# A change to a kernel

A Trainium2 kernel in Tile. Each change is traced through the code before it is run; then its result is given, and at the end why.

## The inputs

From the reference program:

~~~python
D_MODEL = 2048
BATCH = 1
SEQ = 512
DEPTH = 2
CHUNK = 64
Q_BLOCK = 128
N_A = DEPTH // 2
N_B = DEPTH - N_A
RWKV_HEAD = 64
RWKV_HEADS = D_MODEL // RWKV_HEAD
DECAY_LORA = max(32, int(round(1.8 * D_MODEL ** 0.5 / 32)) * 32)
AAA_LORA = max(32, int(round(1.8 * D_MODEL ** 0.5 / 32)) * 32)
GN_EPS = 64e-5
DIFF_HEADS = D_MODEL // 256
DIFF_HEAD_DIM = D_MODEL // DIFF_HEADS // 2
SUBLN_EPS = 1e-5
DEEPNORM_ALPHA = (2.0 * DEPTH) ** 0.25
DEEPNORM_BETA = (8.0 * DEPTH) ** -0.25
LN_EPS = 1e-5
kernel_name = "yoco_rwkv7_diffattn_deepnorm"
_drawn_inputs = setup_inputs
def setup_inputs(seed: int = 0) -> dict:
    key = jax.random.key(seed)
    ks = jax.random.split(key, 32)
    C, H, N, dh = D_MODEL, RWKV_HEADS, RWKV_HEAD, DIFF_HEAD_DIM
    f32 = jnp.float32
    nrm = lambda k, shape, s: jax.random.normal(k, shape, f32) * s
    return {
        "x": jax.random.normal(ks[0], (BATCH, SEQ, C), f32),
        "a_mu_proj": jax.random.uniform(ks[1], (N_A, 4, C), f32),
        "a_mu_lora": jax.random.uniform(ks[2], (N_A, 2, C), f32),
        "a_w_in": nrm(ks[3], (N_A, 4, C, C), C ** -0.5),
        "a_w0": jax.random.uniform(ks[4], (N_A, C), f32, -6.0, 0.0),
        "a_w1": nrm(ks[5], (N_A, C, DECAY_LORA), C ** -0.5),
        "a_w2": nrm(ks[6], (N_A, DECAY_LORA, C), 0.1 * DECAY_LORA ** -0.5),
        "a_a0": nrm(ks[7], (N_A, C), 0.5),
        "a_a1": nrm(ks[8], (N_A, C, AAA_LORA), C ** -0.5),
        "a_a2": nrm(ks[9], (N_A, AAA_LORA, C), 0.3 * AAA_LORA ** -0.5),
        "a_k_k": 0.85 + nrm(ks[10], (N_A, C), 0.05),
        "a_k_a": 1.0 + nrm(ks[11], (N_A, C), 0.05),
        "a_r_k": -0.04 + nrm(ks[12], (N_A, H, N), 0.1),
        "a_gn_g": 1.0 + nrm(ks[13], (N_A, C), 0.05),
        "a_gn_b": nrm(ks[14], (N_A, C), 0.01),
        "a_w_out": nrm(ks[15], (N_A, C, C), C ** -0.5 * DEEPNORM_BETA),
        "w_k_shared": nrm(ks[16], (C, C), C ** -0.5),
        "w_v_shared": nrm(ks[17], (C, C), C ** -0.5),
        "b_w_qg": nrm(ks[18], (N_B, C, 2 * C), C ** -0.5),
        "b_lambda": nrm(ks[19], (N_B, 4, dh), 0.1),
        "b_subln_g": 1.0 + nrm(ks[20], (N_B, 2 * dh), 0.05),
        "b_w_out": nrm(ks[21], (N_B, C, C), C ** -0.5 * DEEPNORM_BETA),
        "ln_g": 1.0 + nrm(ks[22], (DEPTH, C), 0.05),
        "ln_b": nrm(ks[23], (DEPTH, C), 0.01),
    }
def setup_inputs(seed=0):
    import zlib
    import numpy as np
    out = dict(_drawn_inputs(seed))
    spreads = {}
    factors = {'a_mu_lora': 5.817,
     'a_w1': 8.0,
     'a_w2': 8.0,
     'a_a1': 2.852,
     'a_a2': 2.835,
     'a_k_k': 7.453,
     'a_k_a': 6.206,
     'a_gn_g': 6.546,
     'a_gn_b': 25.435,
     'b_lambda': 8.0,
     'b_subln_g': 8.0,
     'ln_b': 3.693}
    for name, (base, spread) in spreads.items():
        noise = np.random.default_rng([zlib.crc32(name.encode()), seed]).standard_normal(out[name].shape)
        drawn = base * np.exp(spread * noise) if base else spread * noise
        out[name] = __import__('jax').numpy.asarray(drawn.astype(out[name].dtype))
    for name, factor in factors.items():
        out[name] = (out[name] * factor).astype(out[name].dtype)
    return out
~~~

## The kernel

This version passes the check below.

~~~python
import math
from contextlib import ExitStack
import numpy as np
import concourse.bass as bass
import concourse.tile as tile
from concourse import mybir
from concourse._compat import with_exitstack
F32 = mybir.dt.float32
F32R = mybir.dt.float32r
I32 = mybir.dt.int32
AF = mybir.ActivationFunctionType
ALU = mybir.AluOpType
AX = mybir.AxisListType
PSUM = bass.MemoryType.PSUM
DRAM = bass.MemoryType.DRAM
P = 128
C = 2048
T = 512
NT = C // P
HALF = 8
L = 64
NCH = T // L
NPAIR = NT
GRP = 4
LORA = 96
K0 = math.exp(-0.5)
ALPHA = (2.0 * 2) ** 0.25
LN_EPS = 1e-5
GN_EPS = 64e-5
SUBLN_EPS = 1e-5
NH = 8
WL = 3
DH = 128
SCALE = DH ** -0.5
LAM_INIT = 0.8 - 0.6 * math.exp(-0.3 * 1)
RSQRT_SEED = float(0x5F1FFFF9)
RS_C = -0.703952253 * 0.375
C_ID, C_ONE, C_OB, C_CEN, C_LE, C_LT, C_HS, C_SC, C_DIST = 0, 128, 256, 384, 512, 576, 640, 642, 1154
N_DIST = 128 + 256 + 384 + 512
N_CONST = C_DIST + N_DIST
VECS = ["mu0", "mu1", "mu2", "mu3", "ml0", "ml1", "w0", "a0", "kk", "ka", "rk", "gg", "gb", "lg0", "lg1", "lb0", "lb1"]
def const_table():
    t = np.zeros((P, N_CONST), np.float32)
    i = np.arange(P)
    same = (i[:, None] // L == i[None, :] // L).astype(np.float32)
    t[:, C_ID:C_ID + P] = np.eye(P)
    t[:, C_ONE:C_ONE + P] = 1.0
    t[:, C_OB:C_OB + P] = same
    t[:, C_CEN:C_CEN + P] = np.eye(P) - same / L
    j = (i % L)[:, None]
    s = np.arange(L)[None, :]
    t[:, C_LE:C_LE + L] = j <= s
    t[:, C_LT:C_LT + L] = j < s
    t[:, C_HS] = i < L
    t[:, C_HS + 1] = i >= L
    t[:, C_SC:C_SC + T] = (np.arange(T) % L != 0)[None, :]
    o = C_DIST
    for b in range(4):
        n = (b + 1) * P
        tq = b * P + i[:, None]
        tk = np.arange(n)[None, :]
        d = np.abs(tq - tk).astype(np.float32)
        d[(tk // L) > (tq // L)] = 1e30
        t[:, o:o + n] = d
        o += n
    return t
class Fill:
    def __init__(self):
        self.t, self.jobs = 0, []
    def add(self, job, delay=0):
        self.jobs.append([self.t + delay, job])
    def tick(self):
        self.t += 1
        for j in list(self.jobs):
            if j[0] <= self.t:
                try:
                    j[0] = self.t + next(j[1])
                except StopIteration:
                    self.jobs.remove(j)
    def drain(self):
        while self.jobs:
            self.tick()
@with_exitstack
def trunk(ctx, tc, xT, wts, vecs, w1, a1, wa2, lamb, subg, consts, outT):
    nc = tc.nc
    V, S, G = nc.vector, nc.scalar, nc.gpsimd
    fill = Fill()
    def mm(*args, **kw):
        tc.keep_in_program_order(nc.tensor.matmul(*args, **kw))
    def transpose(*args):
        tc.keep_in_program_order(nc.tensor.transpose(*args))
    def dma(dst, src):
        tc.keep_in_program_order(nc.sync.dma_start(dst, src))
    def dma_x(dst, src):
        tc.keep_in_program_order(G.dma_start(dst, src))
    const = ctx.enter_context(tc.tile_pool(name="const", bufs=1))
    dram = ctx.enter_context(tc.tile_pool(name="dram", bufs=1, space=DRAM))
    wp = ctx.enter_context(tc.tile_pool(name="wp", bufs=2))
    xa = ctx.enter_context(tc.tile_pool(name="xa", bufs=NT))
    ps_mm = ctx.enter_context(tc.tile_pool(name="ps_mm", bufs=2, space=PSUM))
    cst = const.tile([P, C_SC], F32, name="cst")
    ident = cst[:, C_ID:C_ID + P]
    ones = cst[:, C_ONE:C_ONE + P]
    onesb = cst[:, C_OB:C_OB + P]
    cen = cst[:, C_CEN:C_CEN + P]
    m_le = cst[:, C_LE:C_LE + L]
    m_lt = cst[:, C_LT:C_LT + L]
    hsel = cst[:, C_HS:C_HS + 2]
    vec = const.tile([P, len(VECS), NT], F32, name="vec")
    dma(vec, vecs)
    def vcol(name, m):
        k = VECS.index(name)
        return vec[:, k, m:m + 1]
    omu = const.tile([P, 6, NT], F32, name="omu")
    V.tensor_scalar(omu, vec[:, 0:6], -1.0, 1.0, ALU.mult, ALU.add)
    der = const.tile([P, 4, NT], F32, name="der")
    V.tensor_scalar_mul(der[:, 0], vec[:, VECS.index("w0")], 0.5)
    V.tensor_scalar_mul(der[:, 1], vec[:, VECS.index("a0")], 0.5)
    V.tensor_scalar_mul(der[:, 2], vec[:, VECS.index("ka")], 0.5)
    V.tensor_scalar(der[:, 3], vec[:, VECS.index("ka")], -0.5, 1.0, ALU.mult, ALU.add)
    blocks = [(wts[f"in{i}"], m) for i in range(4) for m in range(NT)] + [(wts["oa"], m) for m in range(NT)]
    order = []
    for h in range(NH):
        order += [(h, kind, e) for kind in ("kvqg" if h < NH - 2 else "kvq") for e in range(2)]
    order += [(h, "g", e) for h in (NH - 2, NH - 1) for e in range(2)]
    blocks += [(wts[kind], 2 * h + e) for h, kind, e in order]
    blocks += [(wts["ob"], m) for m in range(NT)]
    paired = [i * NT for i in range(4)] + [5 * NT]
    QT = 4
    quarters = []
    for b in range(len(blocks)):
        if b in paired:
            quarters += [(b + e, q) for q in range(4) for e in range(2)]
        elif b - 1 not in paired:
            quarters += [(b, q) for q in range(4)]
    halves = [(b, q // 2) for b, q in quarters if q % 2 == 0]
    raws, wparts, place = {}, {}, {bq: i for i, bq in enumerate(quarters)}
    loaded = [0]
    def w_load():
        if loaded[0] < len(halves):
            b, hf = halves[loaded[0]]
            loaded[0] += 1
            w, m = blocks[b]
            raws[b, hf] = wp.tile([P, HALF, P], F32, tag="wraw", name="wraw", bufs=WL)
            dma(raws[b, hf], w[m, :, hf * HALF:(hf + 1) * HALF, :])
    def w_split(i):
        if i < len(quarters):
            b, q = quarters[i]
            k = q % 2 * QT
            raw = raws[b, q // 2][:, k:k + QT]
            hi = wp.tile([P, QT, P], F32R, tag="whi", name="whi", bufs=3)
            lo = wp.tile([P, QT, P], F32R, tag="wlo", name="wlo", bufs=3)
            S.copy(hi, raw)
            V.tensor_sub(lo, raw, hi.bitcast(F32))
            wparts[b, q] = (hi, lo)
            if q % 2:
                w_load()
    at = [0]
    def step(ps, b, kt, xparts):
        k = kt % QT
        if k == 0:
            w_split(place[b, kt // QT] + 2)
        hi, lo = wparts[b, kt // QT]
        xh, xl = xparts[kt]
        mm(ps, lhsT=hi[:, k, :], rhs=xh, start=(kt == 0), stop=False)
        mm(ps, lhsT=hi[:, k, :], rhs=xl, start=False, stop=False)
        mm(ps, lhsT=lo[:, k, :], rhs=xh, start=False, stop=(kt == NT - 1))
    def product(xparts, after=None):
        ps = ps_mm.tile([P, T], F32, tag="mm", name="mm")
        for kt in range(NT):
            step(ps, at[0], kt, xparts)
            if after is not None:
                after(kt)
            fill.tick()
        at[0] += 1
        return ps
    def products(xparts, n, begin, end, make=None, after=None):
        first = 0
        if at[0] in paired:
            pss = [ps_mm.tile([P, T], F32, tag="mm", name="mm") for _ in range(2)]
            for e in range(2):
                begin(e)
            for kt in range(NT + 1):
                if make is not None:
                    make()
                if kt < NT:
                    step(pss[0], at[0], kt, xparts)
                    fill.tick()
                if kt == NT - 1:
                    end(0, pss[0])
                if kt:
                    step(pss[1], at[0] + 1, kt - 1, xparts)
                    fill.tick()
            end(1, pss[1])
            at[0] += 2
            first = 2
        for p in range(first, n):
            begin(p)
            end(p, product(xparts, after if p == n - 1 else None))
    def split(src, pool):
        hi = pool.tile([P, T], F32R, tag="xh", name="xh")
        lo = pool.tile([P, T], F32R, tag="xl", name="xl")
        S.copy(hi, src)
        V.tensor_sub(lo, src, hi.bitcast(F32))
        return hi, lo
    def rsqrt(src, pool, shape, tag, bufs=2, act=False):
        def t(n):
            return pool.tile(shape, F32, tag=tag + n, name="nr" + n, bufs=bufs)
        def square(dst, y, scale):
            if act:
                S.activation(dst, y, AF.Square, scale=scale)
            else:
                V.scalar_tensor_tensor(dst, y, scale * scale, y, ALU.mult, ALU.mult)
        y, u = t("y"), t("u")
        V.tensor_scalar(y.bitcast(I32), src.bitcast(I32), -0.5, RSQRT_SEED, ALU.mult, ALU.add)
        square(u, y, 1.0)
        V.tensor_mul(u, u, src)
        V.scalar_tensor_tensor(y, u, -2.38924456, y, ALU.add, ALU.mult)
        square(u, y, 0.703952253)
        V.tensor_mul(u, u, src)
        V.scalar_tensor_tensor(u, u, -10.0 / 3.0, u, ALU.add, ALU.mult)
        V.scalar_tensor_tensor(y, u, 5.0, y, ALU.add, ALU.mult)
        return y
    def x_tile(m, first=False):
        xt = pm.tile([P, T + 1], F32, tag="xin", name="xin", bufs=3)
        (dma if first else dma_x)(xt, xT[m])
        return xt
    def mix(xt, i, m, on_pool):
        sc, mu = omu[:, i, m:m + 1], vec[:, i, m:m + 1]
        xp = xt[:, 0:T]
        t = pm.tile([P, T], F32, tag="xm", name="xm", bufs=3)
        S.mul(t, xt[:, 1:T + 1], sc)
        if on_pool:
            G.tensor_scalar(xp, xp, mu, 0.0, ALU.mult, ALU.add)
            G.tensor_add(t, t, xp)
        else:
            V.scalar_tensor_tensor(t, xp, mu, t, ALU.mult, ALU.add)
        return t
    class Mixed:
        def __init__(self, i):
            self.i, self.parts, self.x = i, [], []
        def make(self):
            m = len(self.parts)
            while len(self.x) < min(m + 4, NT):
                self.x.append(x_tile(len(self.x), self.i == 0 and len(self.x) < 3))
            lo = xa.tile([P, T], F32R, tag="xl", name="xl")
            hi = xa.tile([P, T], F32R, tag="xh", name="xh")
            raw = mix(self.x[m], self.i, m, m % 3 == 2)
            S.copy(hi, raw)
            V.tensor_sub(lo, raw, hi.bitcast(F32))
            self.parts.append((hi, lo))
        def early(self, kt):
            if kt % 2 == 0:
                self.make()
        def late(self):
            if len(self.parts) < NT:
                self.make()
    def dtile(name, shape):
        return dram.tile(shape, F32, name=name)
    def dtiles(name, shape):
        return [dtile(f"{name}{p}", shape) for p in range(NPAIR)]
    d_r, d_y = (dtiles(n, [P, T]) for n in ("d_r", "d_y"))
    d_ar = dtiles("d_ar", [P, 2, T])
    d_be = dtiles("d_be", [P, NCH, P])
    d_kz = dtiles("d_kz", [P, 2 * T + NCH])
    d_rb = dtiles("d_rb", [P, NCH, L])
    NSYS = GRP * 2 * NCH
    H2 = L // 2
    d_at = [dtile(f"d_at{g}", [NSYS, L, L]) for g in range(NPAIR // GRP)]
    d_x = [dtile(f"d_x{g}", [NSYS, L, L]) for g in range(NPAIR // GRP)]
    d_xt = [dtile(f"d_xt{g}", [NSYS, H2, H2]) for g in range(NPAIR // GRP)]
    lo_, hi_ = slice(0, L), slice(L, P)
    HEADS = ((0, lo_), (1, hi_))
    done = set()
    def until(*keys):
        while not all(k in done for k in keys):
            yield 1
    def ch(t):
        return t.rearrange("p (c t) -> p c t", t=L)
    def over(m, shape):
        return m.rearrange("p (o t) -> p o t", o=1).broadcast_to(shape)
    ctxM = ExitStack()
    pm = ctxM.enter_context(tc.tile_pool(name="pm", bufs=1))
    ctx1 = ExitStack()
    p1 = ctx1.enter_context(tc.tile_pool(name="p1", bufs=1))
    ps_b = [ctx1.enter_context(tc.tile_pool(name="ps_k", bufs=6, space=PSUM))]
    def big():
        return ps_b[0].tile([P, T], F32, tag="big", name="big")
    h_w = p1.tile([LORA, T], F32, name="h_w")
    h_a = p1.tile([LORA, T], F32, name="h_a")
    scm = p1.tile([P, T], F32, name="scm")
    ctx0 = ExitStack()
    p0 = ctx0.enter_context(tc.tile_pool(name="p0", bufs=1, side="right"))
    w2t = {}
    def load_w2(p):
        w2s = p1.tile([LORA, 2, P], F32, tag="w2s", name="w2s", bufs=2)
        dma(w2s, wa2[:, :, p * P:(p + 1) * P])
        w2t[p] = w2s
    def low_rank():
        w1s = p0.tile([P, NT, LORA], F32, name="w1s")
        a1s = p0.tile([P, NT, LORA], F32, name="a1s")
        dma(w1s, w1)
        dma(a1s, a1)
        dma(scm, consts[:, C_SC:C_SC + T])
        yield 4
        ps_w = big()
        ps_a = big()
        for m in range(NT):
            xt = x_tile(m)
            yield 4
            tw = mix(xt, 4, m, False)
            ta = mix(xt, 5, m, True)
            yield 5
            mm(ps_w[:LORA], lhsT=w1s[:, m, :], rhs=tw, start=(m == 0), stop=(m == NT - 1))
            yield 1
            mm(ps_a[:LORA], lhsT=a1s[:, m, :], rhs=ta, start=(m == 0), stop=(m == NT - 1))
        S.activation(h_w, ps_w[:LORA], AF.Tanh)
        S.copy(h_a, ps_a[:LORA])
        done.add("lora")
    def store_r(p, rs):
        yield 3
        dma(d_r[p], rs)
        done.add(("r", p))
    for j in range(WL):
        if j == 2:
            dma(cst, consts[:, :C_SC])
        w_load()
        if j == 0:
            xr = Mixed(0)
            xr.make()
    w_split(0)
    w_split(1)
    xr.make()
    xr.make()
    xk = Mixed(1)
    fill.add(low_rank(), 34)
    def begin_r(p):
        if p == NPAIR - 2:
            load_w2(0)
    def end_r(p, ps):
        rs = p0.tile([P, T], F32, tag="rs", name="rs", bufs=2)
        S.copy(rs, ps)
        fill.add(store_r(p, rs))
    products(xr.parts, NPAIR, begin_r, end_r, xr.late, xk.early)
    while "lora" not in done or ("r", NPAIR - 1) not in done:
        fill.tick()
    ctx0.close()
    ctxI = ExitStack()
    inv = ctxI.enter_context(tc.tile_pool(name="inv", bufs=1, side="right"))
    bda = inv.tile([P, 4, P], F32, name="bda")
    bdx2 = inv.tile([P, 4, P], F32, name="bdx2")
    G.memset(bda, 0.0)
    G.memset(bdx2, 0.0)
    bd1 = [p1.tile([P, NCH, P], F32, name=f"bd1{i}") for i in range(2)]
    for t_ in bd1:
        G.memset(t_, 0.0)
    def t1(name, bufs=1):
        return p1.tile([P, T], F32, tag=name, name=name, bufs=bufs)
    pre = {}
    def decay(p):
        rt = t1("rt", 2)
        dma(rt, d_r[p])
        w2s = w2t.pop(p)
        yield 2
        if p + 1 < NPAIR:
            load_w2(p + 1)
        pw = big()
        mm(pw, lhsT=w2s[:, 0], rhs=h_w, start=True, stop=True)
        sg = t1("sg")
        S.activation(sg, pw, AF.Tanh, scale=0.5, bias=der[:, 0, p:p + 1])
        V.tensor_scalar(sg, sg, 0.5, 0.5, ALU.mult, ALU.add)
        cs = t1("cs")
        V.tensor_tensor_scan(cs, scm, sg, 0.0, ALU.mult, ALU.add)
        gx = p1.tile([P, NCH, L + 1], F32, tag="gx", name="gx", bufs=2)
        G.memset(gx[:, :, 0:1], 1.0)
        S.activation(gx[:, :, 1:L + 1], ch(cs), AF.Exp, scale=-K0)
        gi = t1("gi", 2)
        S.activation(gi, cs, AF.Exp, scale=K0)
        yield 3
        pa = big()
        mm(pa, lhsT=w2s[:, 1], rhs=h_a, start=True, stop=True)
        ta = t1("ta", 2)
        S.activation(ta, pa, AF.Tanh, scale=0.5, bias=der[:, 1, p:p + 1])
        kp = t1("kp", 2)
        S.activation(kp, ta, AF.Identity, scale=der[:, 2, p:p + 1], bias=der[:, 3, p:p + 1])
        AR = p1.tile([P, 2, T], F32, tag="AR1", name="AR1", bufs=2)
        V.tensor_mul(ch(AR[:, 1]), ch(rt), gx[:, :, 1:L + 1])
        kz = p1.tile([P, 2 * T + NCH], F32, tag="kz", name="kz", bufs=2)
        V.tensor_copy(kz[:, 2 * T:], gx[:, :, L:L + 1].rearrange("p c o -> p (c o)"))
        pre[p] = (rt, gx, gi, ta, kp, AR, kz)
    def phase1(p, ks):
        rt, gx, gi, ta, kp, AR, kz = pre.pop(p)
        sq = t1("sq")
        S.activation(sq, ks, AF.Square, scale=vcol("kk", p))
        V.tensor_mul(kp, ks, kp)
        yield 2
        pn = big()
        for b in range(4):
            mm(pn[:, 2 * b:2 * b + 2], lhsT=sq[:, b * P:(b + 1) * P], rhs=hsel, start=True, stop=True)
        nv = p1.tile([P, 8], F32, tag="nv", name="nv", bufs=2)
        V.tensor_scalar_max(nv, pn[:, 0:8], 1e-24)
        rn = rsqrt(nv, p1, [P, 8], "n8")
        rb = p1.tile([P, 8, L], F32, tag="rb", name="rb")
        S.mul(rb, rn.rearrange("p (b o) -> p b o", o=1).broadcast_to([P, 8, L]), RS_C)
        V.scalar_tensor_tensor(kz[:, T:2 * T], rt, vcol("rk", p), kp, ALU.mult, ALU.mult)
        yield 5
        bd = bd1[p % 2]
        pi = big()
        for b in range(4):
            mm(pi[:, b * P:(b + 1) * P], lhsT=rb[:, 2 * b:2 * b + 2, :].rearrange("p a b -> p (a b)"), rhs=ident,
               start=True, stop=True)
        kk = t1("kkn")
        V.scalar_tensor_tensor(kk, ks, vcol("kk", p), pi, ALU.mult, ALU.mult)
        V.tensor_mul(ch(AR[:, 0]), ch(kk), gx[:, :, 0:L])
        V.scalar_tensor_tensor(kk, ta, 1.0, kk, ALU.add, ALU.mult)
        for h, r in HEADS:
            V.scalar_tensor_tensor(bd[r, :, h * L:(h + 1) * L], ch(kk[r]), 0.5, ch(gi[r]), ALU.mult, ALU.mult)
        yield 5
        V.tensor_mul(kz[:, 0:T], kp, gi)
        dma(d_ar[p], AR)
        yield 1
        ab = p1.tile([P, 2, NCH, L], F32, tag="ab", name="ab", bufs=2)
        for q in range(2):
            cq = slice(q * 4, q * 4 + 4)
            pab = big()
            for i in range(4):
                c = q * 4 + i
                mm(pab[:, i * P:(i + 1) * P], lhsT=bd[:, c, :], rhs=AR[:, :, c * L:(c + 1) * L], start=True, stop=True)
            pv = pab.rearrange("p (c two t) -> p c two t", two=2, t=L)
            S.copy(ab[:, 0, cq], pv[:, :, 0])
            V.tensor_tensor(ab[:, 1, cq], pv[:, :, 1], over(m_le, [P, 4, L]), ALU.mult)
            yield 2
        dma(d_kz[p], kz)
        dma(d_be[p], bd)
        yield 3
        dma(d_rb[p], ab[:, 1])
        g, pl = p // GRP, p % GRP
        for h, r in HEADS:
            s0 = (pl * 2 + h) * NCH
            dma(d_at[g][s0:s0 + NCH].rearrange("c j t -> j c t"), ab[r, 0])
        done.add(("p1", p))
    NS = 4
    def solve(g):
        yield from until(("p1", g * GRP + GRP - 1))
        yield 6
        z = inv.tile([P, H2, H2], F32, tag="z", name="z")
        at_ = inv.tile([P, H2, H2], F32, tag="at", name="at")
        for b in range(2):
            q = slice(b * H2, (b + 1) * H2)
            dma(at_[b * NSYS:(b + 1) * NSYS], d_at[g][:, q, q])
        G.memset(z, 0.0)
        G.memset(z.rearrange("p i c -> p (i c)")[:, 0::H2 + 1], 1.0)
        yield 6
        E = G
        for j in range(H2 - 1):
            n = j + 1
            ni = H2 - 1 - j
            tm = inv.tile([P, 256], F32, tag="tm", name="tm")
            tv = tm[:, 0:ni * n].rearrange("p (i c) -> p i c", c=n)
            E.tensor_tensor(tv, z[:, j:j + 1, 0:n].broadcast_to([P, ni, n]),
                            at_[:, j, j + 1:H2].rearrange("p (i o) -> p i o", o=1).broadcast_to([P, ni, n]), ALU.mult)
            E.tensor_tensor(z[:, j + 1:H2, 0:n], z[:, j + 1:H2, 0:n], tv, ALU.subtract)
            yield 2
        zt = inv.tile([P, H2, H2], F32, tag="at", name="zt")
        V.tensor_copy(zt[NSYS:P], z[NSYS:P].rearrange("p i c -> p c i"))
        yield 8
        for b in range(2):
            q = slice(b * H2, (b + 1) * H2)
            dma(d_x[g][:, q, q], z[b * NSYS:(b + 1) * NSYS])
        dma(d_xt[g], zt[NSYS:P])
        done.add(("inv", g))
    def join(g):
        yield from until(("inv", g))
        yield 6
        def sets(ap):
            return ap.rearrange("(e s) j t -> s j e t", s=4)
        for pl in range(GRP):
            sy = slice(pl * 16, pl * 16 + 16)
            x1r = inv.tile([P, NS, H2], F32, tag="x1r", name="x1r")
            for s4 in range(4):
                r = slice(s4 * H2, (s4 + 1) * H2)
                dma(bda[r, :, r], sets(d_at[g][sy, 0:H2, H2:L])[s4])
                dma(bdx2[r, :, r], sets(d_xt[g][sy])[s4])
                dma(x1r[r], sets(d_x[g][sy, 0:H2, 0:H2])[s4])
            yield 10
            pw = big()
            for e in range(NS):
                mm(pw[:, e * H2:(e + 1) * H2], lhsT=bda[:, e, :], rhs=x1r[:, e, :], start=True, stop=True)
            wv = inv.tile([P, NS, H2], F32, tag="wv", name="wv")
            S.copy(wv, pw[:, 0:NS * H2].rearrange("p (e c) -> p e c", c=H2))
            yield 2
            px = big()
            for e in range(NS):
                mm(px[:, e * H2:(e + 1) * H2], lhsT=bdx2[:, e, :], rhs=wv[:, e, :], start=True, stop=True)
            xv = inv.tile([P, NS, H2], F32, tag="xv", name="xv")
            S.mul(xv, px[:, 0:NS * H2].rearrange("p (e c) -> p e c", c=H2), -1.0)
            yield 3
            for s4 in range(4):
                dma(sets(d_x[g][sy, H2:L, 0:H2])[s4], xv[s4 * H2:(s4 + 1) * H2])
            done.add(("x", g * GRP + pl))
        done.add(("solve", g))
    def each_group(f):
        for g in range(NPAIR // GRP):
            yield from f(g)
    fill.add(each_group(solve))
    fill.add(each_group(join))
    xv_ = Mixed(2)
    def begin_k(p):
        fill.add(decay(p), (8, 16, 9)[p] if p < 3 else 0)
    def end_k(p, ps):
        ks = t1("ks", 2)
        S.copy(ks, ps)
        fill.add(phase1(p, ks))
    products(xk.parts, NPAIR, begin_k, end_k, xk.late, xv_.early)
    ctx2 = ExitStack()
    p2 = None
    fixed, vts, lds, sts = {}, {}, {}, {}
    def open_p2():
        nonlocal p2, ps_u, ps_y
        ctx1.close()
        p2 = ctx2.enter_context(tc.tile_pool(name="p2", bufs=2, reuse_waits="tile"))
        ps_b[0] = ctx2.enter_context(tc.tile_pool(name="ps_b", bufs=3, space=PSUM))
        ps_u = ctx2.enter_context(tc.tile_pool(name="ps_u", bufs=2, space=PSUM))
        ps_y = ctx2.enter_context(tc.tile_pool(name="ps_y", bufs=1, space=PSUM))
        for nm in ("K", "X"):
            fixed[nm] = p2.tile([P, NCH, P], F32, name=f"bd{nm}", bufs=1)
            G.memset(fixed[nm], 0.0)
        for i in range(2):
            fixed[i] = p2.tile([P, 2, NCH, P], F32, name=f"qs{i}", bufs=1)
            G.memset(fixed[i], 0.0)
    ps_u = ps_y = None
    def load_b(p):
        yield from until(("p1", p))
        B = p2.tile([P, NCH, P], F32, tag="B", name="B", bufs=1)
        dma(B, d_be[p])
        lds[p] = [B]
    def load_k(p):
        for h, r in HEADS:
            dma(fixed["K"][r, :, (1 - h) * L:(2 - h) * L], ch(d_kz[p][r, 0:T]))
        yield 0
    def load_ar(p):
        AR = p2.tile([P, 2, T], F32, tag="AR", name="AR", bufs=1)
        dma(AR, d_ar[p])
        lds[p].append(AR)
        done.add(("ar", p))
        yield 0
    def load_x(p):
        yield from until(("x", p))
        X = fixed["X"]
        g, pl = p // GRP, p % GRP
        R = p2.tile([P, NCH, 2, L], F32, tag="R", name="R", bufs=1)
        bz = p2.tile([P, T], F32, tag="bz", name="bz", bufs=1)
        gls = p2.tile([P, NCH], F32, tag="gls", name="gls", bufs=3)
        dma(R[:, :, 1, :], d_rb[p])
        dma(bz, d_kz[p][:, T:2 * T])
        dma(gls, d_kz[p][:, 2 * T:])
        for h, r in HEADS:
            s0 = (pl * 2 + h) * NCH
            m_ = h * L + H2
            dma(X[h * L:m_, :, h * L:m_], d_x[g][s0:s0 + NCH, 0:H2, 0:H2].rearrange("c i e -> i c e"))
            dma(X[m_:(h + 1) * L, :, h * L:(h + 1) * L], d_x[g][s0:s0 + NCH, H2:L].rearrange("c i e -> i c e"))
        sts[p] = dict(R=R, bz=bz, gls=gls)
        done.add(("ldx", p))
    def start_loads(p, delay=0):
        for f in (load_b, load_ar, load_x, load_k):
            fill.add(f(p), delay)
    def phase2(p):
        yield from until(("v", p), ("ar", p), ("ldx", p))
        if p >= 2:
            yield from until(("chain", p - 2))
        (B, AR), vt, st = lds.pop(p), vts.pop(p), sts[p]
        R = st["R"]
        K, X, Q = fixed["K"], fixed["X"], fixed[p % 2]
        LAR = p2.tile([P, 2, 2, NCH, L], F32, tag="LAR", name="LAR")
        W = p2.tile([P, 2, NCH, 2, L], F32, tag="W", name="W")
        for h, r in HEADS:
            dma(LAR[r, h], d_ar[p][r].rearrange("p w (c t) -> p w c t", t=L))
        G.memset(W[lo_, 0, 0, 0], 0.0)
        G.memset(W[hi_, 1, 0, 0], 0.0)
        more = p + 1 < NPAIR
        for q in range(2):
            cq = slice(q * 4, q * 4 + 4)
            pt = big()
            for i in range(4):
                transpose(pt[:, i * P:(i + 1) * P], B[:, q * 4 + i, :], ident)
            ptv = pt.rearrange("p (c t) -> p c t", t=P)
            S.copy(R[lo_, cq, 0], ptv[lo_, :, 0:L])
            S.copy(R[hi_, cq, 0], ptv[hi_, :, L:P])
            yield 1
        if more:
            fill.add(load_b(p + 1), 3)
        for q in range(2):
            cq = slice(q * 4, q * 4 + 4)
            pk = big()
            for i in range(4):
                c = q * 4 + i
                mm(pk[:, i * P:(i + 1) * P], lhsT=K[:, c, :], rhs=AR[:, :, c * L:(c + 1) * L], start=True, stop=True)
            pkv = pk.rearrange("p (c two t) -> p c two t", two=2, t=L)
            for h, r in ((0, hi_), (1, lo_)):
                for w, msk in ((0, m_lt), (1, m_le)):
                    V.tensor_tensor(LAR[r, h, w, cq], pkv[r, :, w], over(msk[r], [L, 4, L]), ALU.mult)
            yield 2
        if more:
            fill.add(load_ar(p + 1), 3)
        pt = big()
        for c in range(NCH):
            cs = slice(c * L, (c + 1) * L)
            for h, r in ((0, hi_), (1, lo_)):
                mm(pt[r, cs], lhsT=vt[:, cs], rhs=cen[:, h * L:(h + 1) * L], start=True, stop=True)
            if c % 4 == 3:
                cq = slice(c - 3, c + 1)
                ptv = pt.rearrange("p (c o t) -> p c o t", t=L, o=1)[:, cq]
                S.copy(W[hi_, 0, cq], ptv[hi_].broadcast_to([L, 4, 2, L]))
                S.copy(W[lo_, 1, cq], ptv[lo_].broadcast_to([L, 4, 2, L]))
                yield 1
        for q in range(2):
            cq = slice(q * 4, q * 4 + 4)
            pt = big()
            for i in range(4):
                transpose(pt[:, i * P:(i + 1) * P], K[:, q * 4 + i, :], ident)
            ptv = pt.rearrange("p (c t) -> p c t", t=P)
            S.copy(Q[hi_, 0, cq, 0:L], ptv[hi_, :, 0:L])
            S.copy(Q[lo_, 1, cq, 0:L], ptv[lo_, :, L:P])
            yield 1
        if more:
            fill.add(load_k(p + 1), 3)
        for q in range(2):
            cq = slice(q * 4, q * 4 + 4)
            px = big()
            for i in range(4):
                c = q * 4 + i
                mm(px[:, i * P:(i + 1) * P], lhsT=X[:, c, :], rhs=R[:, c].rearrange("p a t -> p (a t)"), start=True, stop=True)
            pxv = px.rearrange("p (c t) -> p c t", t=P)
            S.mul(Q[lo_, 0, cq], pxv[lo_], -1.0)
            S.mul(Q[hi_, 1, cq], pxv[hi_], -1.0)
            yield 1 + (q == 0)
        pb_ = big()
        mm(pb_, lhsT=onesb, rhs=st["bz"], start=True, stop=True)
        bv = p2.tile([P, T], F32, tag="bv", name="bv")
        V.tensor_mul(bv, vt, pb_)
        if more:
            fill.add(load_x(p + 1), 3)
        st.update(W=W, Q=Q, bv=bv, LAR=LAR)
        yield 1
        done.add(("p2", p))
    def phases2():
        yield 8
        for p in range(NPAIR):
            yield from phase2(p)
    def chains():
        for p in range(NPAIR):
            yield from until(("p2", p))
            yield from chain(p)
            fill.add(post(p), 1)
    def chain(p):
        st = sts[p]
        W, LAR, Q, gls = st["W"], st["LAR"], st["Q"], st["gls"]
        py = ps_y.tile([P, T], F32, tag="y", name="y")
        for c in range(NCH):
            pu = ps_u.tile([P, T], F32, tag="u", name="u")
            for h, r in HEADS:
                mm(pu[r, 0:L], lhsT=LAR[:, h, 0, c], rhs=W[:, h, c, 0], start=True, stop=True)
            with tc.high_priority():
                S.copy(W[lo_, 0, c, 1], pu[lo_, 0:L])
                V.tensor_copy(W[hi_, 1, c, 1], pu[hi_, 0:L])
            cs = slice(c * L, (c + 1) * L)
            gl = gls[:, c:c + 1]
            if c + 1 < NCH:
                nl = p2.tile([P, L], F32, tag="nl", name="nl")
                for h, r in HEADS:
                    G.tensor_scalar(nl[r], W[r, h, c, 0], gl[r], 0.0, ALU.mult, ALU.add)
            yield 1
            if c + 1 < NCH:
                pm_ = ps_u.tile([P, T], F32, tag="u", name="u")
                for h, r in HEADS:
                    mm(pm_[r, 0:L], lhsT=Q[:, h, c, 0:L], rhs=W[:, h, c, 1], start=True, stop=True)
                with tc.high_priority():
                    for h, r in HEADS:
                        V.scalar_tensor_tensor(W[r, h, c + 1, 0], pm_[r, 0:L], gl[r], nl[r], ALU.mult, ALU.add)
            for h, r in HEADS:
                mm(py[r, cs], lhsT=W[:, h, c, 0], rhs=LAR[:, h, 1, c], start=True, stop=False)
                mm(py[r, cs], lhsT=W[:, h, c, 1], rhs=Q[:, h, c, L:P], start=False, stop=True)
            yield 1
        ys = p2.tile([P, T], F32, tag="ys", name="ys", bufs=1)
        S.copy(ys, py)
        st["ys"] = ys
        y2 = p2.tile([P, T], F32, tag="y2", name="y2", bufs=1)
        S.activation(y2, py, AF.Square)
        st["y2"] = y2
        done.add(("chain", p))
    def post(p):
        st = sts.pop(p)
        ys, y2, bv = st["ys"], st["y2"], st["bv"]
        yield 1
        pv = big()
        mm(pv, lhsT=onesb, rhs=y2, start=True, stop=True)
        V.tensor_scalar(y2, pv, 1.0 / L, GN_EPS, ALU.mult, ALU.add)
        rs = rsqrt(y2, p2, [P, T], "ng", 1, True)
        V.scalar_tensor_tensor(ys, ys, RS_C, rs, ALU.mult, ALU.mult)
        V.scalar_tensor_tensor(bv, ys, vcol("gg", p), bv, ALU.mult, ALU.add)
        yield 10
        dma(d_y[p], bv)
        done.add(("y", p))
    xg = Mixed(3)
    def begin_v(p):
        if p == 2:
            while ("p1", NPAIR - 1) not in done:
                fill.tick()
            open_p2()
            start_loads(0)
            fill.add(phases2())
            fill.add(chains())
    def end_v(p, ps):
        vts[p] = pm.tile([P, T], F32, tag="vt", name="vt", bufs=3)
        S.copy(vts[p], ps)
        done.add(("v", p))
    products(xv_.parts, NPAIR, begin_v, end_v, xv_.late, xg.early)
    while ("solve", NPAIR // GRP - 1) not in done:
        fill.tick()
    ctxI.close()
    ctxG = ExitStack()
    pg = ctxG.enter_context(tc.tile_pool(name="pg", bufs=2, side="right", reuse_waits="tile"))
    xb = None
    ths, oparts = {}, []
    def gates():
        for p in range(NPAIR):
            yield from until("xb", ("th", p))
            th = ths.pop(p)
            y = pg.tile([P, T], F32, tag="yl", name="yl")
            dma(y, d_y[p])
            yield 3
            V.scalar_tensor_tensor(y, y, vcol("gb", p), th, ALU.add, ALU.mult)
            hi = xb.tile([P, T], F32R, tag="xh", name="xh")
            lo = xb.tile([P, T], F32R, tag="xl", name="xl")
            S.mul(hi, y, 0.5)
            V.scalar_tensor_tensor(lo, y, 0.5, hi.bitcast(F32), ALU.mult, ALU.subtract)
            oparts.append((hi, lo))
            yield 1
    fill.add(gates())
    GL = 4
    def begin_g(p):
        nonlocal xb
        if p == GL:
            while ("y", NPAIR - 1) not in done:
                fill.tick()
            ctx2.close()
            ctxM.close()
            xb = ctx.enter_context(tc.tile_pool(name="xb", bufs=NT, reuse_waits="tile"))
            done.add("xb")
    def end_g(p, ps):
        th = pg.tile([P, T], F32, tag="th", name="th", bufs=GL + 1)
        S.activation(th, ps, AF.Tanh, scale=0.5)
        V.scalar_tensor_tensor(th, th, 1.0, ps, ALU.add, ALU.mult)
        ths[p] = th
        done.add(("th", p))
    products(xg.parts, NPAIR, begin_g, end_g, xg.late)
    fill.drain()
    ctxG.close()
    class Norm:
        def __init__(self, pool, psum):
            self.pool, self.psum, self.z, self.d_sb = pool, psum, [], None
        def t(self, tag, bufs=1):
            return self.pool.tile([P, T], F32, tag=tag, name=tag, bufs=bufs)
        def add(self, zt, m):
            if m == 0:
                pss = self.psum.tile([P, T], F32, tag="st", name="st")
                mm(pss, lhsT=ones, rhs=zt, start=True, stop=True)
                self.s = self.t("lns")
                S.mul(self.s, pss, 1.0 / P)
                V.tensor_sub(zt, zt, self.s)
                self.a1, self.a2 = zt, self.t("lna2")
                S.activation(self.a2, zt, AF.Square)
            elif m < NT - 1:
                q = self.t("lnq", 2)
                S.activation(q, zt, AF.Square)
                if m == 1:
                    a1 = self.t("lna1")
                    G.tensor_add(a1, self.a1, zt)
                    self.a1 = a1
                else:
                    G.tensor_add(self.a1, self.a1, zt)
                V.tensor_add(self.a2, self.a2, q)
            self.z.append(zt)
        def finish(self):
            last = self.z[-1]
            sq = self.t("lnq", 2)
            S.activation(sq, last, AF.Square)
            pt = self.psum.tile([P, T], F32, tag="st", name="st")
            for i, src in enumerate((self.a1, self.a2, last, sq)):
                for b in range(4):
                    mm(pt[:, i * 4 + b:i * 4 + b + 1], lhsT=src[:, b * P:(b + 1) * P], rhs=ones[:, 0:1],
                       start=True, stop=True)
            def c(n):
                return self.pool.tile([P, 4], F32, tag="lc" + n, name="lc" + n, bufs=1)
            mean, var, sq4 = c("m"), c("v"), c("s")
            V.tensor_scalar_mul(mean, pt[:, 0:4], 1.0 / C)
            V.tensor_scalar(var, pt[:, 4:8], 1.0 / C, LN_EPS, ALU.mult, ALU.add)
            V.scalar_tensor_tensor(mean, pt[:, 8:12], 1.0 / C, mean, ALU.mult, ALU.add)
            V.scalar_tensor_tensor(var, pt[:, 12:16], 1.0 / C, var, ALU.mult, ALU.add)
            V.tensor_mul(sq4, mean, mean)
            V.tensor_sub(var, var, sq4)
            q = rsqrt(var, self.pool, [P, 4], "nl", 1)
            V.scalar_tensor_tensor(mean, mean, RS_C, q, ALU.mult, ALU.mult)
            out = []
            for i, src in enumerate((q, mean)):
                wide = self.t(f"lw{i}")
                v3 = wide.rearrange("p (b t) -> p b t", t=P)
                b3 = src.rearrange("p (b o) -> p b o", o=1).broadcast_to([P, 4, P])
                if i == 0:
                    V.tensor_scalar_mul(v3, b3, RS_C)
                else:
                    S.copy(v3, b3)
                po = self.psum.tile([P, T], F32, tag=f"so{i}", name="so", bufs=1)
                for b in range(4):
                    mm(po[:, b * P:(b + 1) * P], lhsT=wide[:, b * P:(b + 1) * P], rhs=ident, start=True, stop=True)
                out.append(po)
            self.q, self.d = out
        def apply(self, out, z, bias, gain, ngain, on_pool):
            if on_pool:
                if self.d_sb is None:
                    self.d_sb = self.t("lnd")
                    S.copy(self.d_sb, self.d)
                V.tensor_mul(out, z, self.q)
                G.tensor_sub(out, out, self.d_sb)
                S.activation(out, out, AF.Identity, scale=gain, bias=bias)
            else:
                e = self.t("lne", 4)
                S.activation(e, self.d, AF.Identity, scale=ngain, bias=bias)
                V.tensor_mul(out, z, self.q)
                V.scalar_tensor_tensor(out, out, gain, e, ALU.mult, ALU.add)
    ctxL = ExitStack()
    pl_ = ctxL.enter_context(tc.tile_pool(name="pl", bufs=2, reuse_waits="tile"))
    ps_l = ctxL.enter_context(tc.tile_pool(name="ps_l", bufs=2, space=PSUM))
    ln = Norm(pl_, ps_l)
    lt = const.tile([P, 4], F32, name="lt")
    dma(lt, lamb)
    sgt = const.tile([P, 2], F32, name="sgt")
    dma(sgt, subg)
    nlam = const.tile([P, 1], F32, name="nlam")
    def lam():
        V.tensor_scalar_mul(sgt, sgt, 0.5 * (1.0 - LAM_INIT) * RS_C)
        lp = const.tile([P, 2], F32, name="lp")
        V.tensor_mul(lp[:, 0:1], lt[:, 0:1], lt[:, 1:2])
        V.tensor_mul(lp[:, 1:2], lt[:, 2:3], lt[:, 3:4])
        yield 8
        plm = ps_l.tile([P, T], F32, tag="st", name="st")
        mm(plm[:, 0:2], lhsT=ones, rhs=lp, start=True, stop=True)
        S.activation(lp, plm[:, 0:2], AF.Exp)
        V.tensor_sub(nlam, lp[:, 1:2], lp[:, 0:1])
        V.tensor_scalar_add(nlam, nlam, -LAM_INIT)
    fill.add(lam(), 32)
    ngain = const.tile([P, 2, NT], F32, name="ngain")
    k = VECS.index("lg0")
    V.tensor_scalar_mul(ngain, vec[:, k:k + 2], -1.0)
    def resid1(m):
        xt = pl_.tile([P, T], F32, tag="xin", name="xin", bufs=3)
        dma_x(xt, xT[m][:, 1:T + 1])
        yield 6
        if m:
            S.mul(xt, xt, ALPHA)
            G.tensor_sub(xt, xt, ln.s)
        res[m] = xt
    res = {}
    def end_oa(m, ps):
        zf = xa.tile([P, T], F32, tag="xl", name="zt")
        if m == 0:
            V.scalar_tensor_tensor(zf, res[m], ALPHA, ps, ALU.mult, ALU.add)
        else:
            V.tensor_add(zf, res[m], ps)
        ln.add(zf, m)
    products(oparts, NT, lambda m: fill.add(resid1(m), 2), end_oa)
    ln.finish()
    x1 = []
    for m in range(NT):
        t = pl_.tile([P, T], F32, tag="x1t", name="x1t", bufs=6)
        ln.apply(t, ln.z[m], vcol("lb0", m), vcol("lg0", m), ngain[:, 0, m:m + 1], m > 0)
        x1.append(split(t, xa))
    ctxL.close()
    ctxB = ExitStack()
    pb = ctxB.enter_context(tc.tile_pool(name="pb", bufs=2, reuse_waits="tile"))
    ps_s = ctxB.enter_context(tc.tile_pool(name="ps_s", bufs=2, space=PSUM))
    ps_t = ctxB.enter_context(tc.tile_pool(name="ps_t", bufs=2, space=PSUM))
    ps_o = ctxB.enter_context(tc.tile_pool(name="ps_o", bufs=2, space=PSUM))
    dist = pb.tile([P, N_DIST], F32, name="dist", bufs=1)
    dma(dist, consts[:, C_DIST:C_DIST + N_DIST])
    heads = {}
    oparts2 = []
    def attention(h):
        hd = heads[h]
        bias = dist
        ratio = 2.0 ** (-8.0 / NH)
        G.tensor_scalar_mul(bias, dist, -ratio if h == 0 else ratio)
        osb = pb.tile([P, 4, 2 * DH], F32, tag="osb", name="osb", bufs=2)
        ssq = pb.tile([P, 4], F32, tag="ssq", name="ssq")
        vtm = pb.tile([P, 4, 2, P], F32, tag="vtm", name="vtm", bufs=1)
        yield 2
        for e in range(2):
            pt = ps_t.tile([P, T], F32, tag="t", name="t")
            for b in range(4):
                transpose(pt[:, b * P:(b + 1) * P], hd["v"][e][:, b * P:(b + 1) * P], ident)
            S.copy(vtm[:, :, e, :], pt.rearrange("p (b t) -> p b t", t=P))
            yield 1
        done.add(("vtm", h))
        def block(b, off):
            n = (b + 1) * P
            pj, zj = [], []
            for j in range(2):
                pss = ps_s.tile([P, T], F32, tag="s", name="s")
                mm(pss[:, :n], lhsT=hd["q"][j][:, b * P:(b + 1) * P], rhs=hd["k"][j][:, :n], start=True, stop=True)
                sc = pb.tile([P, T], F32, tag=f"sc{j}", name="sc")
                V.scalar_tensor_tensor(sc[:, :n], pss[:, :n], SCALE, bias[:, off:off + n], ALU.mult, ALU.add)
                mx = pb.tile([P, 1], F32, tag="mx", name="mx")
                V.tensor_reduce(mx, sc[:, :n], axis=AX.X, op=ALU.max, negate=True)
                zz = pb.tile([P, 1], F32, tag=f"zz{j}", name="zz")
                S.activation(sc[:, :n], sc[:, :n], AF.Exp, bias=mx, accum_out=zz)
                V.reciprocal(zz, zz)
                pj.append(sc)
                zj.append(zz)
                yield 2
            V.tensor_mul(zj[1], zj[1], nlam)
            V.tensor_scalar_mul(pj[1][:, :n], pj[1][:, :n], zj[1])
            V.scalar_tensor_tensor(pj[0][:, :n], pj[0][:, :n], zj[0], pj[1][:, :n], ALU.mult, ALU.add)
            yield 8
            pt = ps_t.tile([P, T], F32, tag="t", name="t")
            for e in range(b + 1):
                transpose(pt[:, e * P:(e + 1) * P], pj[0][:, e * P:(e + 1) * P], ident)
            at_ = pb.tile([P, T], F32, tag="at", name="at", bufs=1)
            S.copy(at_[:, :n], pt[:, :n])
            yield 3
            po = ps_o.tile([P, T], F32, tag="o", name="o")
            for e in range(b + 1):
                mm(po[:, 0:2 * DH], lhsT=at_[:, e * P:(e + 1) * P], rhs=vtm[:, e].rearrange("p a d -> p (a d)"),
                   start=(e == 0), stop=(e == b))
            S.copy(osb[:, b, :], po[:, 0:2 * DH])
            S.activation(pj[1][:, 0:2 * DH], po[:, 0:2 * DH], AF.Square, accum_out=ssq[:, b:b + 1])
            done.add(("blk", h, b))
        off = 0
        for b in range(4):
            fill.add(block(b, off))
            off += (b + 1) * P
            yield 8
        yield from until(*[("blk", h, b) for b in range(4)])
        V.tensor_scalar(ssq, ssq, 1.0 / (2 * DH), SUBLN_EPS, ALU.mult, ALU.add)
        rr = rsqrt(ssq, pb, [P, 4], "n4")
        for b in range(4):
            S.mul(osb[:, b, :], osb[:, b, :], rr[:, b:b + 1])
        yield 8
        yield from until(("g", h))
        for e in range(2):
            pt = ps_o.tile([P, T], F32, tag="o", name="o")
            for b in range(4):
                transpose(pt[:, b * P:(b + 1) * P], osb[:, b, e * DH:(e + 1) * DH], ident)
            gt = hd["gt"][e]
            V.scalar_tensor_tensor(gt, pt, sgt[:, e:e + 1], gt, ALU.mult, ALU.mult)
            oparts2.append(split(gt, xb))
            yield 1
        done.add(("att", h))
    def end_b(i, ps):
        h, kind, e = order[i]
        hd = heads.setdefault(h, {"k": [], "v": [], "q": [], "gt": []})
        if kind == "g":
            th = pb.tile([P, T], F32, tag=f"gt{e}", name="gt", bufs=1)
            S.activation(th, ps, AF.Tanh, scale=0.5)
            V.scalar_tensor_tensor(th, th, 1.0, ps, ALU.add, ALU.mult)
            hd["gt"].append(th)
            if e == 1:
                done.add(("g", h))
        else:
            t = pb.tile([P, T], F32, tag=f"{kind}{e}", name=f"t{kind}", bufs=2 if kind != "v" else 1)
            S.copy(t, ps)
            hd[kind].append(t)
            if kind == "q" and e == 1:
                fill.add(attention(h))
    products(x1, len(order), lambda i: None, end_b)
    fill.drain()
    ctxB.close()
    pl_ = ctx.enter_context(tc.tile_pool(name="pl2", bufs=2, reuse_waits="tile"))
    ps_l = ctx.enter_context(tc.tile_pool(name="ps_l2", bufs=2, space=PSUM))
    ln = Norm(pl_, ps_l)
    res = {}
    def resid2(m):
        xh, xl = x1[m]
        r = pl_.tile([P, T], F32, tag="rs", name="rs", bufs=3)
        yield 6
        if m:
            V.scalar_tensor_tensor(r, xl.bitcast(F32), ALPHA, ln.s, ALU.mult, ALU.subtract)
        else:
            V.tensor_scalar_mul(r, xl.bitcast(F32), ALPHA)
        V.scalar_tensor_tensor(r, xh.bitcast(F32), ALPHA, r, ALU.mult, ALU.add)
        res[m] = r
    def end_ob(m, ps):
        zt = xa.tile([P, T], F32, tag="xl", name="zt")
        V.tensor_add(zt, res[m], ps)
        ln.add(zt, m)
    products(oparts2, NT, lambda m: fill.add(resid2(m), 2), end_ob)
    ln.finish()
    for m in range(NT):
        zt = ln.z[m]
        ln.apply(zt, zt, vcol("lb1", m), vcol("lg1", m), ngain[:, 1, m:m + 1], m % 3 != 0)
        dma(outT[m], zt)
def _layout(inp):
    a = {k: np.asarray(v) for k, v in inp.items()}
    def wt(w):
        return np.ascontiguousarray(w.reshape(NT, P, NT, P).transpose(2, 1, 0, 3))
    def cols(v):
        return v.reshape(NT, P).T
    d = {}
    xT = a["x"][0].T
    d["xT"] = np.ascontiguousarray(np.concatenate([np.zeros((C, 1), xT.dtype), xT], 1).reshape(NT, P, T + 1))
    for i in range(4):
        d[f"w_in{i}"] = wt(a["a_w_in"][0, i])
    d["w_oa"] = wt(a["a_w_out"][0])
    d["w_k"] = wt(a["w_k_shared"])
    d["w_v"] = wt(a["w_v_shared"])
    d["w_q"] = wt(a["b_w_qg"][0][:, :C])
    d["w_g"] = wt(a["b_w_qg"][0][:, C:])
    d["w_ob"] = wt(a["b_w_out"][0])
    vv = [a["a_mu_proj"][0, i] for i in range(4)] + [a["a_mu_lora"][0, i] for i in range(2)]
    vv += [a["a_w0"][0], a["a_a0"][0], a["a_k_k"][0], a["a_k_a"][0], a["a_r_k"][0].reshape(-1), a["a_gn_g"][0],
           a["a_gn_b"][0], a["ln_g"][0], a["ln_g"][1], a["ln_b"][0], a["ln_b"][1]]
    d["vecs"] = np.ascontiguousarray(np.stack([cols(v) for v in vv], 1))
    for n in ("w1", "a1"):
        d[n] = np.ascontiguousarray(a["a_" + n][0].reshape(NT, P, LORA).transpose(1, 0, 2))
    d["wa2"] = np.ascontiguousarray(np.stack([a["a_w2"][0], a["a_a2"][0]], 1))
    d["lamb"] = np.ascontiguousarray(a["b_lambda"][0].T)
    d["subg"] = np.ascontiguousarray(a["b_subln_g"][0].reshape(2, P).T)
    d["consts"] = const_table()
    return d
def _build(tc, ap, outT):
    wts = {k[2:]: v for k, v in ap.items() if k.startswith("w_")}
    trunk(tc, ap["xT"], wts, ap["vecs"], ap["w1"], ap["a1"], ap["wa2"], ap["lamb"], ap["subg"], ap["consts"], outT)
def kernel(**inputs):
    import concourse.bacc as bacc
    from concourse.bass_utils import run_bass_kernel_spmd
    arrs = _layout(inputs)
    nc = bacc.Bacc("TRN2", target_bir_lowering=False, num_devices=1)
    ap = {k: nc.dram_tensor(f"in_{k}", v.shape, mybir.dt.from_np(v.dtype), kind="ExternalInput").ap()
          for k, v in arrs.items()}
    outT = nc.dram_tensor("outT", (NT, P, T), F32, kind="ExternalOutput").ap()
    with tile.TileContext(nc, schedule_with_timeline_sim=True) as tc:
        _build(tc, ap, outT)
    r = run_bass_kernel_spmd(nc, [{f"in_{k}": v for k, v in arrs.items()}], core_ids=[0])
    o = r.results[0]["outT"]
    return np.ascontiguousarray(o.reshape(C, T).T).reshape(1, T, C)
~~~

## The check

Each version is built for the chip and then run in the instruction-level simulator with its race detector on. The run must end, and the outputs must be finite and agree with the reference within bounds. A version can fail by a data race, a semaphore race, a deadlock, NaN or inf, wrong values, a read of memory that it has not written, or a refusal by the build. The simulator fills memory that was never written with NaN and refuses most reads of bytes that still belong to an earlier tile. Tile gives a tile its slot at its first write; tiles of one tag take their slots in the order in which the code first writes them, while other ready work may be reordered; a deadlock over slots is found when the kernel is built. The race detector takes semaphore waits and drains, with what follows from them, as order. Queue order serves between TensorE's matmuls and transposes, except in the row-tile case below; on another engine it does not order a compute instruction's write after an earlier compute instruction's read, whatever the distance. It also counts as data races, when nothing orders them, two engines on one PSUM bank and 32-partition quadrant, reads included; two matmuls from different row tiles of one tiling mode into one bank and quadrant; and two Pool instructions in which different Q7 cores both read or both write the same 16 partitions, the cores being counted from each operand's start partition. A wait on an engine's compute instruction covers its earlier compute instructions. Most reads of SBUF or PSUM bytes last written under another tensor's name are refused, padding included.

## Change 1, to the kernel above

~~~diff
--- before.py
+++ after.py
@@ -142,7 +142,7 @@
             loaded[0] += 1
             w, m = blocks[b]
             raws[b, hf] = wp.tile([P, HALF, P], F32, tag="wraw", name="wraw", bufs=WL)
-            dma(raws[b, hf], w[m, :, hf * HALF:(hf + 1) * HALF, :])
+            S.dma_start(raws[b, hf], w[m, :, hf * HALF:(hf + 1) * HALF, :])
     def w_split(i):
         if i < len(quarters):
             b, q = quarters[i]
@@ -548,7 +548,7 @@
         yield from until(("x", p))
         X = fixed["X"]
         g, pl = p // GRP, p % GRP
-        R = p2.tile([P, NCH, 2, L], F32, tag="R", name="R", bufs=1)
+        R = sts[p]["R"]
         bz = p2.tile([P, T], F32, tag="bz", name="bz", bufs=1)
         gls = p2.tile([P, NCH], F32, tag="gls", name="gls", bufs=3)
         dma(R[:, :, 1, :], d_rb[p])
@@ -559,17 +559,19 @@
             m_ = h * L + H2
             dma(X[h * L:m_, :, h * L:m_], d_x[g][s0:s0 + NCH, 0:H2, 0:H2].rearrange("c i e -> i c e"))
             dma(X[m_:(h + 1) * L, :, h * L:(h + 1) * L], d_x[g][s0:s0 + NCH, H2:L].rearrange("c i e -> i c e"))
-        sts[p] = dict(R=R, bz=bz, gls=gls)
+        sts[p].update(bz=bz, gls=gls)
         done.add(("ldx", p))
     def start_loads(p, delay=0):
-        for f in (load_b, load_ar, load_x, load_k):
+        for f in (load_b, load_ar, load_k):
             fill.add(f(p), delay)
     def phase2(p):
-        yield from until(("v", p), ("ar", p), ("ldx", p))
+        yield from until(("v", p), ("ar", p))
         if p >= 2:
             yield from until(("chain", p - 2))
-        (B, AR), vt, st = lds.pop(p), vts.pop(p), sts[p]
-        R = st["R"]
+        (B, AR), vt = lds.pop(p), vts.pop(p)
+        R = p2.tile([P, NCH, 2, L], F32, tag="R", name="R", bufs=1)
+        st = sts[p] = dict(R=R)
+        fill.add(load_x(p), 2)
         K, X, Q = fixed["K"], fixed["X"], fixed[p % 2]
         LAR = p2.tile([P, 2, 2, NCH, L], F32, tag="LAR", name="LAR")
         W = p2.tile([P, 2, NCH, 2, L], F32, tag="W", name="W")
@@ -595,11 +597,13 @@
             for i in range(4):
                 c = q * 4 + i
                 mm(pk[:, i * P:(i + 1) * P], lhsT=K[:, c, :], rhs=AR[:, :, c * L:(c + 1) * L], start=True, stop=True)
+                if i == 1:
+                    yield 1
             pkv = pk.rearrange("p (c two t) -> p c two t", two=2, t=L)
             for h, r in ((0, hi_), (1, lo_)):
                 for w, msk in ((0, m_lt), (1, m_le)):
                     V.tensor_tensor(LAR[r, h, w, cq], pkv[r, :, w], over(msk[r], [L, 4, L]), ALU.mult)
-            yield 2
+            yield 1
         if more:
             fill.add(load_ar(p + 1), 3)
         pt = big()
@@ -624,22 +628,23 @@
             yield 1
         if more:
             fill.add(load_k(p + 1), 3)
+        yield from until(("ldx", p))
         for q in range(2):
             cq = slice(q * 4, q * 4 + 4)
             px = big()
             for i in range(4):
                 c = q * 4 + i
                 mm(px[:, i * P:(i + 1) * P], lhsT=X[:, c, :], rhs=R[:, c].rearrange("p a t -> p (a t)"), start=True, stop=True)
+                if i == 1:
+                    yield 1
             pxv = px.rearrange("p (c t) -> p c t", t=P)
             S.mul(Q[lo_, 0, cq], pxv[lo_], -1.0)
             S.mul(Q[hi_, 1, cq], pxv[hi_], -1.0)
-            yield 1 + (q == 0)
+            yield 1
         pb_ = big()
         mm(pb_, lhsT=onesb, rhs=st["bz"], start=True, stop=True)
         bv = p2.tile([P, T], F32, tag="bv", name="bv")
         V.tensor_mul(bv, vt, pb_)
-        if more:
-            fill.add(load_x(p + 1), 3)
         st.update(W=W, Q=Q, bv=bv, LAR=LAR)
         yield 1
         done.add(("p2", p))
@@ -662,7 +667,7 @@
                 mm(pu[r, 0:L], lhsT=LAR[:, h, 0, c], rhs=W[:, h, c, 0], start=True, stop=True)
             with tc.high_priority():
                 S.copy(W[lo_, 0, c, 1], pu[lo_, 0:L])
-                V.tensor_copy(W[hi_, 1, c, 1], pu[hi_, 0:L])
+                S.copy(W[hi_, 1, c, 1], pu[hi_, 0:L])
             cs = slice(c * L, (c + 1) * L)
             gl = gls[:, c:c + 1]
             if c + 1 < NCH:
~~~

### Trace

**Step 1, inventory.**
- `w_load`: the weight DMA moves from `dma` (sync queue, kept in program order) to `S.dma_start`. Tag `wraw`, 3 slots.
- `load_x`: `R` comes from `sts[p]["R"]`; `bz` and `gls` join that dict through `update`.
- `start_loads`: `load_x` leaves the tuple.
- `phase2` head: the `("ldx", p)` gate goes; `R` is made here; `load_x(p)` is queued with delay 2.
- `pk` loops: a `yield 1` after the second matmul; the trailing yield falls from 2 to 1.
- `px` loops: an `until(("ldx", p))` in front, a mid-loop yield, and a trailing yield of 1.
- End of `phase2`: `load_x(p + 1)` is removed.
- `chain`: the upper-half copy of `pu` into `W` moves from VectorE to ScalarE.

**Step 2, the weight DMA.** ScalarE may issue a plain DMA, and the copy has one dtype (F32 to F32), so no cast arises. The Trainium skill's DMA page gives SP/ACT as the path for plain copies as well as for transposes. Does a refill overwrite a slot still being read? The readers are `S.copy(hi, raw)` and `V.tensor_sub(lo, raw, hi.bitcast(F32))`. A DMA's data write is not ordered by issue behind ScalarE's read, so issue order alone proves nothing. The refill must wait for the VectorE subtract, which itself needs `hi`, the copy's result. Thus that wait covers both reads. `S.copy` into `hi` waits for matmuls of three quarters earlier, already emitted. The refill follows `if q % 2` after both quarters of some half, and three halves were preloaded; nothing later in the code is needed.

**Step 3, who writes `R`, `bz`, `gls`, `X` first.** In `phase2(p)` the dict is created before `fill.add(load_x(p), 2)`, so `sts[p]["R"]` exists. `st` is the same dict object, so `st["bz"]` is present once `ldx` is done. The new `until(("ldx", p))` stands before the reads of `X`, `R` and `bz`. `R[lo_, cq, 0]` and `R[hi_, cq, 0]` are written by the two transpose rounds, `R[:, :, 1, :]` by the DMA; together they are the whole tile. `X` off-diagonal blocks keep the one `memset`; each DMA rewrites the same regions.

**Step 4, single slots.** `R` and `bz` have bufs=1. Their old tiles are last read by the `px` and `pb_` matmuls of `phase2(p-1)`, emitted before `phase2(p)` starts, since `phases2` runs them in sequence. The `X` overwrite has the same readers. `gls` has 3 slots: tile p needs p-3 free, and chain(p-2) is done by the gate, so chain(p-3) is too. No wait points to later code.

**Step 5, was the old `ldx` gate also protecting `K`?** `load_k(p+1)` is queued with delay 3 after the K transposes. The rest of `phase2(p)` takes 2 + 2 ticks in `px` and 1 at the end, 5 in all. So `load_k(p+1)` runs at tick 3, before `phase2(p+1)` can start. For p=0, `start_loads` queues b, ar, k with no delay, and `phases2` first yields 8. Here the margin of two ticks closes it. `load_b(p+1)` precedes `load_ar(p+1)` by 4 ticks, so `lds[p+1].append` finds its list.

**Step 6, length of `phase2`.** Old to `bv`: 2+4+2+2+3 = 13 ticks. New: 2+4+2+2+4 = 14, then 1 to `p2`. Let chain(p-2) finish at tick t. `phases2` is earlier in the job list, so `phase2(p)` starts at t+1 and sets `p2` at t+16. Chain(p-1) starts at t and takes 16 ticks, ending at t+16, when `p2` is already set in that same tick. The 16-tick cadence holds.
`bv` has two slots: post(p-2) emits its DMA at t+1+1+10 = t+12, and `bv(p)` is written at t+15. It is free of a forward wait.
`vt` has three slots: vt(2) comes at about 16 ticks after `open_p2` and vt(3) at 32; `bv(0)` is at 9+14 = 23. At steady state vt(p) lies about 11 ticks after bv(p-3). This margin is enough.

**Step 7, will `ldx` arrive?** Each group's solve takes some 80 ticks and each join about 15 per pair. Groups run from mid K phase, so x(8) is near 60 ticks after `open_p2` against a need near 140, and x(15) near 190 against 250. Even if late, `until` only yields, and the join jobs do not need `phase2`. No circular wait appears.

**Step 8, half-filled PSUM tiles across a yield.** `big` has three slots. While `px` or `pk` holds two of four matmuls, the tick can add one tile from join and one from post; phase 1 is finished before `open_p2`. That is three live at most, and both extra tiles have their readers emitted with them. Does interleaving corrupt the bank? Each matmul is its own group with `start=True`, writing disjoint columns, and nothing accumulates in this bank; clearing bits leaves the data, as the Trainium skill says on PSUM. The ScalarE or VectorE read comes after all four.
During the `pk` yield, `AR` and `K` have no new writer: `load_ar(p+1)` and `load_k(p+1)` are queued later. `load_x(p)` touches only `R`, `bz`, `gls`, `X`.

**Step 9, sync queue order.** The `LAR` DMAs now precede `load_x(p)`. Their slot was freed by chain(p-2), already emitted. `load_x(p)` reads `d_x` after `("x", p)`, set after the join's writing DMAs were emitted, and `d_rb`, `d_kz` from phase 1. All waits point backwards.

**Step 10, the chain copy.** `S.copy(W[hi_, 1, c, 1], pu[hi_, 0:L])` has source and destination on partitions 64–127, PSUM to SBUF, legal for ScalarE. Both reads of `pu` now share one engine, so they cannot collide. The state matmul and the `py` matmul that read `W[:, h, c, 1]` take a dependency on the copy through the tile accesses. Values are the same.

**Step 11, weighing.** Space does not grow. The riskiest new access is the late DMA into `R` and `X` inside `phase2`; `yield from until(("ldx", p))` before the `px` loop closes it, and the sequence of `phases2` closes the overwrite. The other risk, a slot cycle through `big`, `vt` or `bv`, is excluded by the tick counts. The forecast is a pass.

Verdict before the run: it passes the check (chance of passing: 87 in 100).

### Result

The version passed the check.

## Why change 1 passed

A near version deadlocked:

~~~text
DeadlockException: Deadlock detected!
Tile W_9996 (needed by I-9999, InstMemset from kernel.py::578) is waiting for a slot of tag 'W' (without tag= or offset=, a tile's tag is its name) of pool 'p2' (bufs=2); all of that tag's slots are held by W_9166, W_9601.
Tile vt_9573 (needed by I-9574, InstTensorCopy from kernel.py::719) is waiting for a slot of tag 'vt' (without tag= or offset=, a tile's tag is its name) of pool 'pm' (bufs=3); all of that tag's slots are held by vt_8570, vt_8904, vt_9205.
[cut]
~~~

From that version to this one:

~~~diff
--- before.py
+++ after.py
@@ -549,5 +549,5 @@
         X = fixed["X"]
         g, pl = p // GRP, p % GRP
-        R = p2.tile([P, NCH, 2, L], F32, tag="R", name="R", bufs=1)
+        R = sts[p]["R"]
         bz = p2.tile([P, T], F32, tag="bz", name="bz", bufs=1)
         gls = p2.tile([P, NCH], F32, tag="gls", name="gls", bufs=3)
@@ -560,15 +560,17 @@
             dma(X[h * L:m_, :, h * L:m_], d_x[g][s0:s0 + NCH, 0:H2, 0:H2].rearrange("c i e -> i c e"))
             dma(X[m_:(h + 1) * L, :, h * L:(h + 1) * L], d_x[g][s0:s0 + NCH, H2:L].rearrange("c i e -> i c e"))
-        sts[p] = dict(R=R, bz=bz, gls=gls)
+        sts[p].update(bz=bz, gls=gls)
         done.add(("ldx", p))
     def start_loads(p, delay=0):
-        for f in (load_b, load_ar, load_x, load_k):
+        for f in (load_b, load_ar, load_k):
             fill.add(f(p), delay)
     def phase2(p):
-        yield from until(("v", p), ("ar", p), ("ldx", p))
+        yield from until(("v", p), ("ar", p))
         if p >= 2:
             yield from until(("chain", p - 2))
-        (B, AR), vt, st = lds.pop(p), vts.pop(p), sts[p]
-        R = st["R"]
+        (B, AR), vt = lds.pop(p), vts.pop(p)
+        R = p2.tile([P, NCH, 2, L], F32, tag="R", name="R", bufs=1)
+        st = sts[p] = dict(R=R)
+        fill.add(load_x(p), 2)
         K, X, Q = fixed["K"], fixed["X"], fixed[p % 2]
         LAR = p2.tile([P, 2, 2, NCH, L], F32, tag="LAR", name="LAR")
@@ -627,4 +629,5 @@
         if more:
             fill.add(load_k(p + 1), 3)
+        yield from until(("ldx", p))
         for q in range(2):
             cq = slice(q * 4, q * 4 + 4)
@@ -643,6 +646,4 @@
         bv = p2.tile([P, T], F32, tag="bv", name="bv")
         V.tensor_mul(bv, vt, pb_)
-        if more:
-            fill.add(load_x(p + 1), 3)
         st.update(W=W, Q=Q, bv=bv, LAR=LAR)
         yield 1
~~~

The riskiest place is the pace of `phase2` against the three `vt` slots.

In the near version `load_x(p + 1)` was queued after `bv` with delay 3, and the next `phase2` waited for `("ldx", p)`. That makes a period of 14+3+1 = 18 ticks, while V products come every 16. Counted from `open_p2`, `bv(12)` falls at 9+216+14 = 239, but `vt(15)` is emitted at 224. Its copy holds one of two `mm` slots. The first gate pair's second product needs that slot just after tick 226, and `tc.keep_in_program_order` puts `pb_` and the remaining chain matmuls behind it.

That fits the message: `vt_9573` (likely pair 15) waits on three held slots, and `W_9996` (likely pair 13) waits on `W_9166`, whose chain spans 222 to 238.

Here `fill.add(load_x(p), 2)` runs inside `phase2(p)`, so the load leaves the loop between pairs. The body takes 15 ticks and the chain gate sets the pace at 16. `bv(12)` then falls at 215. `yield from until(("ldx", p))` still guards the reads. The slot rule comes from the check and message, the tick counts from the code.

On a chip. No chip run of this version is shown, and a pass in the simulator leaves that open.

The trace in hindsight. Step 6 decided it: it compares the 16-tick chain cadence with the `vt` and `bv` slots.

Step 6 is false in "vt(p) lies about 11 ticks after bv(p-3)". `phase2(p)` starts at 41+16(p-2) for p of 2 or more, so `bv(p-3)` is at 16p-25 and `vt(p)` at 16p-16: 9 ticks. It also left out the two `mm` slots and the gate pair, which turn a late `vt` copy into a cycle.

Step 2 is false for paired products in "already emitted". At `kt` 4, `step(pss[0], ...)` calls `w_split` for the quarter that reuses the slot of the second block's first quarter, and that quarter's `kt` 3 matmuls are emitted only by the following `step(pss[1], ...)`. No cycle follows, because those matmuls read tiles that are already split and do not need the new `hi` or `lo`.

Step 7 is too easy on lateness in "Even if late, `until` only yields". A late `ldx` delays `bv`, and the near version shows that enough delay closes a cycle through `vt` and `mm`. What keeps this version clear is that each `x` arrives before its need.

Step 11 ranks the DMA into `R` and `X` as riskiest; the near run points to the `vt` pace.

The pass settles the build's slot doubts of steps 4, 6 and 8 and the orders of steps 2 and 9 in the simulator.

To carry over. When yields are added to a generator that runs beside products of fixed length, recount its full period, delayed loads and gates included. Multiply the lag over all pairs, and compare the last slot release with the next in-order matmul that needs the blocked PSUM slot.
